# A change to a kernel

A Trainium2 kernel in Tile for eight cores. Each change is traced through the code before it is run; then its result is given, and at the end why.

## The inputs

From the reference program:

~~~python
D_MODEL = 1024
BATCH = 1
SEQ = 512
DEPTH = 2
MEM_LEN = 256
D_FF = 2816
D_CONV = 512
CONV_WIDTH = 31
D_SGU = 512
SGU_GROUPS = 4
SGU_CHUNK = 128
SGU_GROUP_DIM = D_SGU // SGU_GROUPS
NSA_HEADS = 8
NSA_KV_GROUPS = 2
NSA_HEADS_PER_GROUP = NSA_HEADS // NSA_KV_GROUPS
NSA_HEAD_DIM = 64
CMP_LEN = 32
CMP_STRIDE = 16
SEL_BLOCK = 64
TOP_N = 16
WINDOW = 512
Q_BLOCK = 128
X_HEADS = 4
X_HEAD_DIM = 128
N_BRANCHES = 3
NEG_INF = -1e30
FORCE_SCORE = 1e4
EPS = 1e-6
COLS_CONV = 2 * D_CONV
COLS_SGU = 2 * D_SGU
COLS_Q = NSA_HEADS * NSA_HEAD_DIM
COLS_KV = 3 * 2 * NSA_KV_GROUPS * NSA_HEAD_DIM
COLS_NSA_GATE = NSA_HEADS * 3
COLS_MERGE = N_BRANCHES * D_MODEL
IN_COLS = COLS_CONV + COLS_SGU + COLS_Q + COLS_KV + COLS_NSA_GATE + COLS_MERGE
SPLITS = [COLS_CONV,
          COLS_CONV + COLS_SGU,
          COLS_CONV + COLS_SGU + COLS_Q,
          COLS_CONV + COLS_SGU + COLS_Q + COLS_KV,
          COLS_CONV + COLS_SGU + COLS_Q + COLS_KV + COLS_NSA_GATE]
~~~

The reference program's inputs, by name, type and shape, before any split over the cores:

~~~text
x: bfloat16 [1, 512, 1024]
mem: bfloat16 [1, 256, 1024]
norm_ffn1: bfloat16 [2, 1024]
ffn1_wi: bfloat16 [2, 1024, 5632]
ffn1_wo: bfloat16 [2, 2816, 1024]
norm_mix: bfloat16 [2, 1024]
w_in: bfloat16 [2, 1024, 6424]
conv_w: bfloat16 [2, 31, 512]
conv_b: bfloat16 [2, 512]
conv_ln_g: bfloat16 [2, 512]
conv_ln_b: bfloat16 [2, 512]
conv_out: bfloat16 [2, 512, 1024]
sgu_norm: bfloat16 [2, 512]
sgu_ws: bfloat16 [2, 4, 128, 128]
sgu_b: bfloat16 [2, 4, 128]
sgu_out: bfloat16 [2, 512, 1024]
nsa_q_norm: bfloat16 [2, 64]
nsa_k_norm: bfloat16 [2, 3, 64]
cmp_pe: bfloat16 [2, 2, 32, 64]
cmp_w1: bfloat16 [2, 2, 2048, 64]
cmp_w2: bfloat16 [2, 2, 64, 64]
nsa_out: bfloat16 [2, 512, 1024]
w_out: bfloat16 [2, 1024, 1024]
norm_xattn: bfloat16 [2, 1024]
mem_norm: bfloat16 [2, 1024]
xq: bfloat16 [2, 1024, 512]
xkv: bfloat16 [2, 1024, 1024]
xq_norm: bfloat16 [2, 128]
xk_norm: bfloat16 [2, 128]
xo: bfloat16 [2, 512, 1024]
norm_ffn2: bfloat16 [2, 1024]
ffn2_wi: bfloat16 [2, 1024, 5632]
ffn2_wo: bfloat16 [2, 2816, 1024]
~~~

## The kernel

This version passes the check below. Parts that the changes do not touch are left out, as marked.

~~~python
import ml_dtypes
import numpy as np
import concourse.bass as bass
from concourse import mybir
from concourse.kernels.custom_comms.mesh import (
    tile_mesh_allgather_device,
    tile_mesh_alltoall_device,
)
A = mybir.ActivationFunctionType
OP = mybir.AluOpType
AX = mybir.AxisListType
BF = mybir.dt.bfloat16
# ... lines 13 to 18 stand in the diff
TH = 256
TS = 32
EPS = 1e-6
# ... lines 22 to 35 left out
def _tables():
# ... lines 37 to 45 left out
    id2 = np.concatenate([np.eye(64), np.eye(64)], 0).astype(np.float32)
# ... lines 47 to 51 left out
        rows[h, 0] = sl * 256 * (pos // 256)
        rows[h, 1] = sl * (pos % 256)
    return tab, rows
# ... lines 55 to 61 stand in the diff
    pid = nc.sync.partition_id()
    pools = {}
    import contextlib
    with contextlib.ExitStack() as st:
        def sb(name, bufs=1):
            return st.enter_context(tc.sbuf_pool(name=name, bufs=bufs))
        cp = sb("const")
        wp = sb("weights")
        stp = sb("state")
        ap = sb("act", 1)
        xp = sb("xchg", 1)
        sm = sb("small", 2)
        rq = sb("rsqrt", 1)
        ps_mm = st.enter_context(tc.psum_pool(name="ps_mm", bufs=3))
        ps_s = st.enter_context(tc.psum_pool(name="ps_s", bufs=1))
# ... lines 77 to 83 stand in the diff
            return ps_x.tile([128, 512], F32, name=name, tag="sm")
        def small16(name, dt=HF):
            return ps_x.tile([128, 1024], dt, name=name, tag="sm")
        def rsq(out, x, eps, scale=1.0):
            P, n = out.shape[0], out.shape[1]
# ... lines 89 to 99 stand in the diff
        dma(out=tab[:], in_=tab_d[:, :])
        ident, dmask, triu = tab[:, 0:128], tab[:, 128:256], tab[:, 256:384]
        cmask, id2, validb = tab[:, 384:512], tab[:, 512:576], tab[:, 576:580]
# ... lines 103 to 119 left out
        gT = [{} for _ in range(L)]
        for l in range(L):
            for key, rws, width in (("a", G1R, 128), ("b", G2R, 64)):
# ... lines 123 to 132 left out
                pt = small16(f"gps{key}{l}", BF)
# ... lines 134 to 148 left out
            wi = wp.tile([128, 8, 704], BF, name=f"wi{which}_{l}", tag="wi", bufs=2)
            wo = wp.tile([128, 3, 1024], BF, name=f"wo{which}_{l}", tag="wo", bufs=2)
# ... lines 151 to 160 left out
        def load_mid(l):
            w = {}
            win = ins["w_in"]
            wch = wp.tile([128, 8, 704], BF, name=f"wch{l}", tag="wch")
            wtk = wp.tile([128, 8, 387], BF, name=f"wtk{l}", tag="wtk")
            def cols(dst, o, off, n):
                dma(out=dst[:, :, o:o + n], in_=win[l, :, bass.ds(off, n)].rearrange("(k p) n -> p k n", p=128))
            kv = 2560
            grp = (pid // 4) * 64
            cols(wtk, 0, pid * 64 + 2048, 64)
            cols(wtk, 64, grp + kv + 2 * 128, 64)
            cols(wtk, 128, grp + kv + 4 * 128, 64)
            cols(wtk, 192, pid * 3 + 3328, 3)
            cols(wtk, 195, grp + kv + 3 * 128, 64)
# ... lines 175 to 190 stand in the diff
            dma(out=pe[:], in_=ins["cmp_pe"][l].rearrange("i l d -> (i l) d"))
            cwr = wp.tile([16, 128], BF, name=f"cwr{l}", tag="cwr")
            V.memset(cwr[:], 0.0)
            dma(out=cwr[0:15, :].rearrange("i (e c) -> i e c", e=2), in_=ins["conv_w"][l, 0:30, :].rearrange("(i e) c -> i e c", e=2))
            dma(out=cwr[15:16, 0:64], in_=ins["conv_w"][l, 30:31, :])
            wsr = wp.tile([128, 128], BF, name=f"wsr{l}", tag="wsr")
            dma(out=wsr[:], in_=ins["sgu_ws"][l, bass.ds(pid // 2, 1)].rearrange("a t s -> (a t) s"))
            sbr = wp.tile([1, 128], BF, name=f"sbr{l}", tag="sbr")
# ... lines 199 to 206 stand in the diff
            for i, nm in enumerate(("conv_out", "sgu_out", "nsa_out", "xo")):
                t_ = w3[:, i] if i < 3 else xo[:]
                for kk in range(0, 4, 2):
                    dma(out=t_[:, kk:kk + 2, :], in_=ins[nm][l, kk * 128:(kk + 2) * 128, :].rearrange("(k p) n -> p k n", p=128))
                w[nm] = t_
            wout = wp.tile([128, 8, 1024], BF, name=f"wout{l}", tag="wout")
            for kk in range(0, 8, 2):
                dma(out=wout[:, kk:kk + 2, :], in_=ins["w_out"][l, kk * 128:(kk + 2) * 128, :].rearrange("(k p) n -> p k n", p=128))
            w["w_out"] = wout
            xq = wp.tile([128, 8, 512], BF, name=f"xq{l}", tag="xq")
            for kk in range(0, 8, 4):
                dma(out=xq[:, kk:kk + 4, :], in_=ins["xq"][l, kk * 128:(kk + 4) * 128, :].rearrange("(k p) n -> p k n", p=128))
            w["xq"] = xq
        def prep_mid(l, w):
            pt = small16(f"cwps{l}", BF)
            PE.transpose(pt[:, 0:16], w["cwr"][:, :], ident[:16, :16])
            cwT = wp.tile([128, 16], F32, name=f"cwT{l}", tag="cwT")
# ... lines 224 to 230 stand in the diff
            wsT = wp.tile([128, 128], BF, name=f"wsT{l}", tag="wsT")
            V.tensor_tensor(wsT[:], pt[:, 0:128], triu, op=OP.mult)
# ... lines 233 to 246 stand in the diff
        kcT = stp.tile([66, 32], HF, name="kcT")
        V.memset(qT[64:66, :], 1.0)
        qA = stp.tile([128, T], HF, name="qA")
        kA = [stp.tile([128, T], HF, name=f"kA{i}") for i in range(2)]
        kcA = stp.tile([128, 32], HF, name="kcA")
        for i in range(2):
            dma(out=kT[i][64:66, :], in_=rows_d[bass.ds(pid, 1), :, 0:512].rearrange("a r n -> (a r) n"))
# ... lines 254 to 260 stand in the diff
        wffn[0, 1] = load_ffn(0, 1)
        for h in range(2):
            pt = small16(f"xps{h}", BF)
            for ct in range(8):
# ... lines 265 to 273 stand in the diff
                mm(p[:, 0:TS], ones_d[:], sq[:, ct, :], ct == 0, ct == 7)
            rs = sm.tile([128, TS], F32, name="rs", tag="rs")
            rsq(rs[:], p[:, 0:TS], EPS)
            def view(t_):
                return t_[:].rearrange("p (t c) -> p c t", c=8) if tok else t_[:].rearrange("p (c t) -> p c t", c=8)
# ... lines 279 to 282 left out
            V.tensor_tensor(hg[:], hg[:], bc(rs[:], 1, [128, 8, TS]), op=OP.mult)
            S.copy(view(n), hg[:])
            nl = xp.tile([128, 8 * TS], HF, name="nshl", tag=f"nshl{h}")
            V.tensor_tensor(view(nl), hg[:], view(n), op=OP.subtract)
            return n, nl
# ... lines 288 to 307 stand in the diff
                    for k in range(8):
                        for i, n_ in enumerate(na):
# ... lines 310 to 316 stand in the diff
                    V.tensor_tensor(hh[:sz, m, :], u[:sz], p[:sz, TH:2 * TH], op=OP.mult)
                else:
                    V.tensor_tensor(u[:sz], u[:sz], p[:sz, TH:2 * TH], op=OP.mult)
                    S.copy(hh[:sz, m, :], u[:sz])
                    V.tensor_tensor(hs[1][:sz, m, :], u[:sz], hh[:sz, m, :], op=OP.subtract)
            if hl:
                ys, yr = xl[h]
            else:
                ys = xp.tile([128, 8, 8, TS], HF, name="ys", tag=f"ys{h}")[:]
                yr = xp.tile([128, 8, 8 * TS], HF, name="yr", tag=f"yr{h}")[:]
            for cp_ in range(4):
                p = bank("fyp")
                for e in range(2):
                    ct = 2 * cp_ + e
                    for m, (o, sz) in enumerate(MT):
                        for i, h_ in enumerate(hs):
                            mm(p[:, e * TH:(e + 1) * TH], wo[:sz, m, ct * 128:(ct + 1) * 128], h_[:sz, m, :],
                               m == 0 and i == 0, m == 2 and i == len(hs) - 1)
                dst = ys[:, :, 2 * cp_:2 * cp_ + 2, :].rearrange("p s c t -> p c s t")
                srcp = p[:, :].rearrange("p (c s t) -> p c s t", c=2, s=8)
                if cp_ % 2 == 0:
# ... lines 338 to 344 stand in the diff
                    V.tensor_tensor(yr[:, 0:w_], yr[:, 0:w_], yr[:, w_:2 * w_], op=OP.add)
                V.scalar_tensor_tensor(hf, yr[:, 0], 0.25, hf, op0=OP.mult, op1=OP.add)
            else:
                p = small("yrp")
# ... lines 349 to 351 left out
        def mix_gates(h, na, w):
            gs = mixs[h][:, 0]
            for b in range(3):
                p = bank("gp")
                for k in range(8):
# ... lines 357 to 363 stand in the diff
            S.activation(x2[:P, 0:n], x, A.Square)
            inner = ap.tile([128, 256], F32, name="gin", tag="u", bufs=2)
            V.scalar_tensor_tensor(inner[:P, 0:n], x2[:P, 0:n], 1.0 / 0.044715, x, op0=OP.add, op1=OP.mult)
            th = x2
# ... lines 368 to 380 left out
        def mix_in(l, h, na, w):
            r = {}
            t0 = h * TH
# ... lines 384 to 387 left out
            gate = sm.tile([128, 2, 3], F32, name="gate", tag=f"gate{h}")
            vg = ap.tile([128, 2, 64], F32, name="vg", tag=f"vg{h}")
            vss = sm.tile([128, 2], F32, name="vss", tag=f"vss{h}")
            for j in range(2):
                tt = 2 * h + j
# ... lines 393 to 396 left out
                sq = ap.tile([128, 3, 64], F32, name="qsq", tag="qsq")
# ... lines 398 to 406 left out
                if tt == 0:
                    V.tensor_tensor(gate[:, j, 0:1], gate[:, j, 0:1], validb[:, 0:1], op=OP.mult)
                S.copy(vtk[:, tt].rearrange("p a d -> p (a d)"), p[:, 195:323])
                gelu2(vg[:, j, :], p[:, 323:387], 128, 64)
                vsq = ap.tile([128, 64], F32, name="vsq", tag="vsq")
# ... lines 412 to 418 stand in the diff
                pt = small("qkps")
                for j in range(2):
                    PE.transpose(pt[:64, j * 128:(j + 1) * 128], qk[:, j, i, :], id32[:])
                put_qk(dst, dA, cs, pt[:64, 0:256], gain, hl, i == 0)
            pa = bank("pa")
            for e in range(2):
# ... lines 425 to 435 stand in the diff
                    mm(pu[:64, 0:TH], w["ch"][:, k, 256:320], n_[:, :, k], k == 0 and i == 0, k == 7 and i == nn - 1)
            ug = ap.tile([64, TH], F32, name="ug", tag=f"ug{h}")
            gelu2(ug[:], pu[:64, 0:TH], 64, TH)
            r["ug"] = ug
            return r
        def mix_branch(l, h, r, w):
            g = gT[l]
            t0 = h * TH
# ... lines 444 to 459 stand in the diff
            for i in range(2):
                mm(pk[:nb, i * 64:(i + 1) * 64], hb[:, i, 0:nb], w["cw2"][:, i, :])
            V.tensor_scalar(vc[h][:nb, :], pk[:nb, 64:128], 0.5, None, op0=OP.mult)
# ... lines 463 to 469 left out
            pt = small("kcps")
# ... lines 471 to 473 left out
            for j in range(2):
                tt = 2 * h + j
                ln = (tt + 1) * 128
                q_ = qT[:, tt * 128:(tt + 1) * 128]
                ps = ps_s.tile([128, 2, 512], F32, name="sc", tag="sc")
# ... lines 479 to 485 left out
                if hl:
                    mm(pcs[:, 0:nbt], qA[:, tt * 128:(tt + 1) * 128], kcA[:, 0:nbt], False, False)
                mm(pcs[:, 0:nbt], ident, cmask[:, tt * 32:tt * 32 + nbt], False, True)
                nm = sm.tile([128, 3], F32, name="nm", tag="nm")
# ... lines 490 to 515 stand in the diff
                pTc = ap.tile([16, 2, 128], HF, name="pTcs", tag="pTcs", bufs=2)
                for hh_ in range(h + 1):
                    V.tensor_copy(pTc[:NBLK[hh_], hh_, :], ptc[:NBLK[hh_], hh_ * 128:(hh_ + 1) * 128])
                po = small("po")
                first = True
                for hh_ in range(h + 1):
                    mm(po[:64, 0:128], vc[hh_][:NBLK[hh_], :], pTc[:NBLK[hh_], hh_, :], first, False)
# ... lines 523 to 529 stand in the diff
                mm(pcv[:64, 0:TH], w["cdg"][:, i, :], hp[:, t0 + 2 * i:t0 + 2 * i + TH], i == 0, i == 15)
            V.tensor_scalar(bs[:, :, 0, :], pcv[:64, 0:TH].rearrange("p (s t) -> p s t", s=8), 0.5, g["conv_b"], op0=OP.mult, op1=OP.add)
            vst = sm.tile([128, 2], F32, name="vst", tag="vst")
            V.tensor_reduce(vst[:], r["vsa"][:].rearrange("p r j -> p j r"), axis=AX.X, op=OP.add)
# ... lines 534 to 536 left out
            for j in range(2):
                vn = ap.tile([128, 64], HF, name="vn", tag="vn", bufs=2)
                V.scalar_tensor_tensor(vn[:], r["vg"][:, j, :], vrs[:, j:j + 1], w["sgn"][:], op0=OP.mult, op1=OP.mult)
                mm(pm[:64, j * 128:(j + 1) * 128], vn[:], w["wsT"][:], True, False)
                mm(pm[:64, j * 128:(j + 1) * 128], ones_x[0:1, 0:64], w["sbr"][0:1, :], False, True)
            V.scalar_tensor_tensor(bs[:, :, 1, :], r["ug"][:].rearrange("p (s t) -> p s t", s=8), 0.5,
# ... lines 543 to 549 stand in the diff
            xc = br[:, :, 0, :]
# ... lines 551 to 561 stand in the diff
                mm(p2[:64, 0:TS], ones_c[0:64, 0:64], sq[:, r_, :], r_ == 0, r_ == 7)
            rs = sm.tile([64, TS], F32, name="lrs", tag="lrs")
            rsq(rs[:], p2[:64, 0:TS], EPS, 64.0)
            V.tensor_tensor(xm[:], xm[:], bc(rs[:], 1, [64, 8, TS]), op=OP.mult)
            V.tensor_tensor(xm[:], xm[:], bc(g["conv_ln_g"], 2, [64, 8, TS]), op=OP.mult)
# ... lines 567 to 580 stand in the diff
                    for k in range(4):
                        mm(p[:, ct * TS:(ct + 1) * TS], w[nm][:, k, ct * 128:(ct + 1) * 128], bx[:, b, k, :], k == 0, k == 3)
                V.scalar_tensor_tensor(ms[:, min(b, 1)], gv[:, :, b, :], 1.0, p[:, 0:8 * TS].rearrange("p (c t) -> p c t", c=8),
# ... lines 584 to 590 stand in the diff
                for k in range(8):
                    mm(p[:, ct * TS:(ct + 1) * TS], w["w_out"][:, k, ct * 128:(ct + 1) * 128], mb[:, k, :], k == 0, k == 7)
            hf = hT[h][:].rearrange("p c t -> p (c t)")
            V.scalar_tensor_tensor(hf, p[:, 0:8 * TS], 0.5, hf, op0=OP.mult, op1=OP.add)
        def xattn(l, h, w):
# ... lines 596 to 598 left out
            ns = [n_[:].rearrange("p (c t) -> p c t", c=8) for n_ in norm_shard(h, g["norm_xattn"], hl=hl) if n_ is not None]
            p = bank("xqp")
            for hd in range(4):
                for k in range(8):
# ... lines 603 to 619 stand in the diff
            s_ = small("xs")
            for hd in range(4):
                o_ = s_[hd * 32:(hd + 1) * 32, 0:256]
                c_ = slice(hd * TS, (hd + 1) * TS)
                mm(o_, qx[:, c_], KT[:, hd, :], True, not hl)
                if hl:
                    mm(o_, ql[:, c_], KT[:, hd, :], False, False)
# ... lines 627 to 649 stand in the diff
                for hd in range(4):
                    mm(py[:, ct * TS:(ct + 1) * TS], w["xo"][:, hd, ct * 128:(ct + 1) * 128], oT[:, hd * TS:(hd + 1) * TS], hd == 0, hd == 3)
            hf = hT[h][:].rearrange("p c t -> p (c t)")
            V.tensor_tensor(hf, py[:, 0:8 * TS], hf, op=OP.add)
        mem = [None, None]
# ... lines 655 to 661 stand in the diff
            memr = sc2[:, 0:2048].rearrange("p (m d) -> p m d", m=2)
# ... lines 663 to 676 stand in the diff
            for m in range(2):
                V.tensor_scalar(memn[:, m, :], memr[:, m, :], mrs[:, m:m + 1], None, op0=OP.mult)
            for c4 in range(0, 8, 2):
                pt = small("memps")
                for c in range(2):
                    for m in range(2):
                        PE.transpose(pt[:, c * 256 + m * 128:c * 256 + (m + 1) * 128], memn[:, m, (c4 + c) * 128:(c4 + c + 1) * 128], id32[:])
# ... lines 684 to 706 stand in the diff
                    rs = ap.tile([128, 256], F32, name="kmrs", tag="u", bufs=2)
                    for c in range(2):
                        rsq(rs[:, c * 128:(c + 1) * 128], p2[:, c * 128:(c + 1) * 128], 128 * EPS, 64.0)
                    V.scalar_tensor_tensor(rs[:], src, gT[l]["xqk"][:, 1:2], rs[:], op0=OP.mult, op1=OP.mult)
# ... lines 711 to 713 left out
                for m in range(2):
                    pt = small("vmps")
# ... lines 716 to 719 left out
        lo_t = wp.tile([128, 2, 8, 8 * TS], HF, name="nlo", tag="wi", bufs=2)
        na = [ag_norm(h, gT[0]["norm_ffn1"], lo=lo_t) for h in range(2)]
        xs3 = wp.tile([128, 6, 2048], BF, name="xscr3", tag="w3")
        xs1 = wp.tile([128, 2, 2048], BF, name="xscr1", tag="xo")
# ... lines 724 to 772 stand in the diff
~~~

## The check

Each version is built for the chip and then run in the instruction-level simulator with its race detector on. The run must end, and the outputs must be finite and agree with the reference within bounds. A version can fail by a data race, a semaphore race, a deadlock, NaN or inf, wrong values, a read of memory that it has not written, or a refusal by the build. The simulator fills memory that was never written with NaN and refuses most reads of bytes that still belong to an earlier tile. Tile gives a tile its slot at its first write; tiles of one tag take their slots in the order in which the code first writes them, while other ready work may be reordered; a deadlock over slots is found when the kernel is built.

## Change 1, to the kernel above

~~~diff
--- before.py
+++ after.py
@@ -13,6 +13,10 @@
 HF = mybir.dt.float16
 F32 = mybir.dt.float32
 I32 = mybir.dt.int32
+RS_M = 1.5856994809035072e9
+RS_A = -3.320374383509904
+RS_B = 4.953648754356055
+RS_S = 6.934214796974336
 RG = [list(range(8))]
 L = 2
 T = 512
@@ -55,7 +59,14 @@
 def kernel(tc, ins, outs):
     nc = tc.nc
     V, S, PE, G = nc.vector, nc.scalar, nc.tensor, nc.gpsimd
-    dma = nc.sync.dma_start
+    gate = [None]
+    def dma(out, in_):
+        i_ = nc.sync.dma_start(out=out, in_=in_)
+        if gate[0] is not None:
+            tc.add_manual_dep(i_.ins, gate[0].ins.name,
+                              mybir.DependencyInfo(mybir.DependencyClass.Sync, mybir.DependencyReason.DATA),
+                              reason="weight loads yield to the first exchange")
+        return i_
     tab_np, rows_np = _tables()
     tab_d = nc.inline_tensor(tab_np.astype(ml_dtypes.bfloat16), name="tabs")
     rows_d = nc.inline_tensor(rows_np.astype(np.float16), name="alibi_rows")
@@ -77,7 +88,7 @@
         ps_t = st.enter_context(tc.psum_pool(name="ps_t", bufs=1))
         ps_x = st.enter_context(tc.psum_pool(name="ps_x", bufs=2))
         def mm(out, lhsT, rhs, start=True, stop=True):
-            PE.matmul(out, lhsT=lhsT, rhs=rhs, start=start, stop=stop)
+            return PE.matmul(out, lhsT=lhsT, rhs=rhs, start=start, stop=stop)
         def bank(name):
             return ps_mm.tile([128, 512], F32, name=name, tag="mm")
         def small(name, dt=F32):
@@ -89,11 +100,13 @@
             xe = rq.tile([128, n], F32, name="rqx", tag=f"rqx{n}")[:P]
             t_ = rq.tile([128, n], F32, name="rqt", tag=f"rqt{n}")[:P]
             V.tensor_scalar(xe, x, scale, eps, op0=OP.mult, op1=OP.add)
-            V.tensor_scalar(out.bitcast(I32), xe.bitcast(I32), -0.5, float(0x5F3759DF), op0=OP.mult, op1=OP.add)
-            for _ in range(2):
-                V.scalar_tensor_tensor(t_, out, -0.5, out, op0=OP.mult, op1=OP.mult)
-                V.tensor_tensor(t_, t_, xe, op=OP.mult)
-                V.scalar_tensor_tensor(out, t_, 1.5, out, op0=OP.add, op1=OP.mult)
+            V.tensor_scalar(out.bitcast(I32), xe.bitcast(I32), -0.5, RS_M, op0=OP.mult, op1=OP.add)
+            V.scalar_tensor_tensor(t_, out, RS_S, out, op0=OP.mult, op1=OP.mult)
+            V.tensor_tensor(t_, t_, xe, op=OP.mult)
+            V.scalar_tensor_tensor(t_, t_, RS_A, t_, op0=OP.add, op1=OP.mult)
+            V.scalar_tensor_tensor(out, t_, RS_B, out, op0=OP.add, op1=OP.mult)
+        def ST(h):
+            return h
         def bc(ap_, axis, shape):
             return ap_.unsqueeze(axis).to_broadcast(shape)
         tab = cp.tile([128, 4 * 128 + 64 + 4], BF, name="tab")
@@ -175,16 +188,13 @@
             cols(wtk, 259, grp + kv + 5 * 128, 64)
             cols(wtk, 323, pid * 64 + 1536, 64)
             cols(wch, 0, grp + kv, 64)
-            cols(wch, 64, pid * 64, 64)
-            cols(wch, 128, grp + kv + 128, 64)
+            cols(wch, 64, grp + kv + 128, 64)
+            cols(wch, 128, pid * 64, 64)
             cols(wch, 192, pid * 64 + 512, 64)
             cols(wch, 256, pid * 64 + 1024, 64)
             for b in range(3):
                 cols(wch, 320 + b * 128, pid * 128 + 3352 + b * 1024, 128)
             w["ch"], w["tk"] = wch, wtk
-            cw1 = wp.tile([64, 2, 32, 64], BF, name=f"cw1_{l}", tag="cw1")
-            for i in range(2):
-                dma(out=cw1[:, i], in_=ins["cmp_w1"][l, i].rearrange("(l d) j -> d l j", d=64))
             cw2 = wp.tile([64, 2, 64], BF, name=f"cw2_{l}", tag="cw2")
             dma(out=cw2[:], in_=ins["cmp_w2"][l].rearrange("i j d -> j i d"))
             pe = wp.tile([64, 64], BF, name=f"pe{l}", tag="pe")
@@ -199,8 +209,13 @@
             dma(out=sbr[:], in_=ins["sgu_b"][l, bass.ds(pid // 2, 1), :])
             sgn = wp.tile([128, 64], BF, name=f"sgn{l}", tag="sgn")
             dma(out=sgn[:], in_=ins["sgu_norm"][l:l + 1, :].to_broadcast([128, 64]))
-            w.update(cw1=cw1, cw2=cw2, pe=pe, cwr=cwr, wsr=wsr, sbr=sbr, sgn=sgn)
+            w.update(cw2=cw2, pe=pe, cwr=cwr, wsr=wsr, sbr=sbr, sgn=sgn)
             return w
+        def load_cw1(l, w):
+            cw1 = wp.tile([128, 32, 64], BF, name=f"cw1_{l}", tag="cw1")
+            for i in range(2):
+                dma(out=cw1[i * 64:(i + 1) * 64], in_=ins["cmp_w1"][l, i].rearrange("(l d) j -> d l j", d=64))
+            w["cw1"] = cw1
         def load_mid_b(l, w):
             w3 = wp.tile([128, 3, 4, 1024], BF, name=f"w3_{l}", tag="w3")
             xo = wp.tile([128, 4, 1024], BF, name=f"xo{l}", tag="xo")
@@ -224,7 +239,7 @@
             V.tensor_copy(cwT[:], pt[:, 0:16])
             cdg = wp.tile([128, 16, 64], BF, name=f"cdg{l}", tag="cdg")
             for i in range(16):
-                G.tensor_scalar(cdg[:, i, :], id2, cwT[:, i:i + 1], None, op0=OP.mult)
+                V.tensor_scalar(cdg[:, i, :], id2, cwT[:, i:i + 1], None, op0=OP.mult)
             w["cdg"] = cdg
             pt = small16(f"wsps{l}", BF)
             PE.transpose(pt[:, 0:128], w["wsr"][:, :], ident)
@@ -233,14 +248,16 @@
             w["wsT"] = wsT
             pt = small16(f"peps{l}", BF)
             PE.transpose(pt[:64, 0:64], w["pe"][:, :], ident[:64, :64])
-            peT = wp.tile([64, 64], BF, name=f"peT{l}", tag="peT")
-            V.tensor_copy(peT[:], pt[:64, 0:64])
-            pb = small(f"pebps{l}")
+            peT = wp.tile([128, 32], BF, name=f"peT{l}", tag="peT")
+            for i in range(2):
+                V.tensor_copy(peT[i * 64:(i + 1) * 64], pt[:64, i * 32:(i + 1) * 32])
+            pb = [small(f"pebps{l}{i}") for i in range(2)]
             for i in range(2):
                 for q in range(32):
-                    mm(pb[:64, i:i + 1], w["cw1"][:, i, q, :], peT[:, i * 32 + q:i * 32 + q + 1], q == 0, q == 31)
+                    mm(pb[i][:64, 0:1], w["cw1"][i * 64:(i + 1) * 64, q, :], peT[i * 64:(i + 1) * 64, q:q + 1], q == 0, q == 31)
             peb = wp.tile([64, 2], F32, name=f"peb{l}", tag="peb")
-            V.tensor_copy(peb[:], pb[:64, 0:2])
+            for i in range(2):
+                V.tensor_copy(peb[:, i:i + 1], pb[i][:64, 0:1])
             w["peb"] = peb
         qT = stp.tile([66, T], HF, name="qT")
         kT = [stp.tile([66, T], HF, name=f"kT{i}") for i in range(2)]
@@ -254,7 +271,7 @@
         dma(out=kcT[64:66, :], in_=rows_d[bass.ds(pid, 1), :, 512:544].rearrange("a r n -> (a r) n"))
         hp = stp.tile([128, 544], HF, name="hp")
         V.memset(hp[:], 0.0)
-        kvc = stp.tile([64, 2, T], HF, name="kvc")
+        kvc = stp.tile([128, T], HF, name="kvc")
         vtk = stp.tile([128, 4, 2, 64], HF, name="vtk")
         vc = [stp.tile([16, 64], HF, name=f"vc{h}") for h in range(2)]
         wffn = {}
@@ -265,9 +282,9 @@
                 PE.transpose(pt[:, ct * TS:(ct + 1) * TS], xin[h][:, ct * 128:(ct + 1) * 128], ident[:TS, :TS])
             V.tensor_copy(hT[h][:].rearrange("p c t -> p (c t)"), pt[:, 0:8 * TS])
         def norm_shard(h, g, tok=False, hl=False):
-            sq = ap.tile([128, 8, TS], HF, name="sq", tag="sq")
+            sq = ap.tile([128, 8, TS], HF, name="sq", tag=f"sq{h}")
             S.activation(sq[:], hT[h][:], A.Square, scale=0.125)
-            hg = ap.tile([128, 8, TS], F32, name="hg", tag="hg")
+            hg = ap.tile([128, 8, TS], F32, name="hg", tag=f"hg{h}")
             V.tensor_tensor(hg[:], hT[h][:], bc(g, 2, [128, 8, TS]), op=OP.mult)
             p = small("nps")
             for ct in range(8):
@@ -288,20 +305,21 @@
         def ag_norm(h, g, tok=False, lo=None):
             n, nl = norm_shard(h, g, tok, lo is not None)
             na = xp.tile([128, 8, 8 * TS], HF, name="nall", tag=f"nall{h}")
-            tile_mesh_allgather_device(tc, na[:], n[:], "R P F -> S P R F", replica_groups=RG)
+            tile_mesh_allgather_device(tc, na[:], n[:], "R P F -> S P R F", replica_groups=RG, stream=ST(h))
             res = [na[:]]
             if lo is not None:
-                tile_mesh_allgather_device(tc, lo[:, h], nl[:], "R P F -> S P R F", replica_groups=RG)
+                tile_mesh_allgather_device(tc, lo[:, h], nl[:], "R P F -> S P R F", replica_groups=RG, stream=ST(h))
                 res.append(lo[:, h])
             if tok:
                 return [r.rearrange("p r (t c) -> p (r t) c", c=8) for r in res]
             return [r.rearrange("p r (c t) -> p r c t", c=8) for r in res]
+        first = []
         def ffn(h, na, wi, wo, xl=None):
             hl = xl is not None
             hh = ap.tile([128, 3, TH], HF, name="hh", tag=f"hh{h}")
             hs = [hh]
             if hl:
-                hs.append(ap.tile([128, 3, TH], HF, name="hhl", tag="pr", bufs=2))
+                hs.append(xp.tile([128, 3, TH], HF, name="hhl", tag=f"ys{h}"))
             for m, (o, sz) in enumerate(MT):
                 p = bank("ffp")
                 for half in range(2):
@@ -310,7 +328,8 @@
                             mm(p[:sz, half * TH:(half + 1) * TH], wi[:, k, half * 352 + o:half * 352 + o + sz],
                                n_[:, :, k, :], k == 0 and i == 0, k == 7 and i == len(na) - 1)
                 th = ap.tile([128, TH], F32, name="th", tag="th", bufs=2)
-                S.activation(th[:sz], p[:sz, 0:TH], A.Tanh, scale=0.5)
+                i_ = S.activation(th[:sz], p[:sz, 0:TH], A.Tanh, scale=0.5)
+                first.append(i_)
                 u = ap.tile([128, TH], F32, name="u", tag="u", bufs=2)
                 V.scalar_tensor_tensor(u[:sz], th[:sz], 1.0, p[:sz, 0:TH], op0=OP.add, op1=OP.mult)
                 if not hl:
@@ -338,7 +357,7 @@
                     S.copy(dst, srcp)
                 else:
                     V.tensor_copy(dst, srcp)
-            tile_mesh_alltoall_device(tc, yr, ys.rearrange("p s c t -> p s (c t)"), replica_groups=RG)
+            tile_mesh_alltoall_device(tc, yr, ys.rearrange("p s c t -> p s (c t)"), replica_groups=RG, stream=ST(h))
             hf = hT[h][:].rearrange("p c t -> p (c t)")
             if hl:
                 for w_ in (4, 2, 1):
@@ -357,7 +376,7 @@
                     mm(p[:, 0:TH], w["ch"][:, k, 320 + b * 128:448 + b * 128], na[0][:, :, k], k == 0, k == 7)
                 S.activation(gs[:, :, b, :], p[:, 0:TH].rearrange("p (s t) -> p s t", s=8), A.Tanh, scale=0.5)
             gr = mixr[h][:, 0]
-            tile_mesh_alltoall_device(tc, gr, gs.rearrange("p s b t -> p s (b t)"), replica_groups=RG)
+            tile_mesh_alltoall_device(tc, gr, gs.rearrange("p s b t -> p s (b t)"), replica_groups=RG, stream=ST(h))
             return gr
         def gelu2(out, x, P, n):
             x2 = ap.tile([128, 256], F32, name="gx2", tag="th", bufs=2)
@@ -412,7 +431,7 @@
                 S.activation(vsq[:], vg[:, j, :], A.Square, accum_out=vss[:, j:j + 1])
             r["gate"] = gate
             vsa = xp.tile([128, 8, 2], F32, name="vsa", tag=f"vsa{h}")
-            tile_mesh_allgather_device(tc, vsa[:], vss[:], "R P F -> S P R F", replica_groups=RG)
+            tile_mesh_allgather_device(tc, vsa[:], vss[:], "R P F -> S P R F", replica_groups=RG, stream=ST(h))
             r["vg"], r["vsa"] = vg, vsa
             cs = slice(t0, t0 + TH)
             for i, (dst, dA, gain) in enumerate(((qT, qA, g["nsa_q_norm"]), (kT[0], kA[0], g["kg8"][:, 1:2]), (kT[1], kA[1], g["kg8"][:, 2:3]))):
@@ -425,11 +444,11 @@
                 for k in range(8):
                     for i, n_ in enumerate(na):
                         mm(pa[:, e * TH:(e + 1) * TH], w["ch"][:, k, e * 128:(e + 1) * 128], n_[:, :, k], k == 0 and i == 0, k == 7 and i == nn - 1)
-            S.copy(kvc[:, :, t0:t0 + TH], pa[0:64, :].rearrange("p (e t) -> p e t", e=2))
+            S.copy(kvc[:, t0:t0 + TH], pa[:, 0:TH])
             th = ap.tile([128, TH], F32, name="cth", tag="u", bufs=2)
-            S.activation(th[64:128], pa[64:128, TH:2 * TH], A.Tanh, scale=0.5)
-            V.scalar_tensor_tensor(hp[0:64, 30 + t0:30 + t0 + TH], th[64:128], 1.0, pa[64:128, 0:TH], op0=OP.add, op1=OP.mult)
-            V.scalar_tensor_tensor(hp[64:128, 29 + t0:29 + t0 + TH], th[64:128], 1.0, pa[64:128, 0:TH], op0=OP.add, op1=OP.mult)
+            S.activation(th[0:64], pa[64:128, TH:2 * TH], A.Tanh, scale=0.5)
+            V.scalar_tensor_tensor(hp[0:64, 30 + t0:30 + t0 + TH], th[0:64], 1.0, pa[0:64, TH:2 * TH], op0=OP.add, op1=OP.mult)
+            V.scalar_tensor_tensor(hp[64:128, 29 + t0:29 + t0 + TH], th[0:64], 1.0, pa[0:64, TH:2 * TH], op0=OP.add, op1=OP.mult)
             pu = bank("pu")
             for k in range(8):
                 for i, n_ in enumerate(na):
@@ -444,16 +463,16 @@
             bs = mixs[h][0:64, 1]
             hl = l == 0
             nb, b0 = NBLK[h], BLK0[h]
-            pc = small("cps")
+            pc = [small(f"cps{i}") for i in range(2)]
             for i in range(2):
                 for q in range(32):
                     st_ = 16 * b0 + q
-                    mm(pc[:64, i * 32:i * 32 + nb], w["cw1"][:, i, q, :], kvc[:, i, st_:st_ + 16 * (nb - 1) + 1:16], q == 0, q == 31)
+                    mm(pc[i][:64, 0:nb], w["cw1"][i * 64:(i + 1) * 64, q, :], kvc[i * 64:(i + 1) * 64, st_:st_ + 16 * (nb - 1) + 1:16], q == 0, q == 31)
             hid = sm.tile([64, 2, 16], F32, name="hid", tag="hid")
             cth = sm.tile([64, 2, 16], F32, name="cmt", tag="cmt")
             hb = sm.tile([64, 2, 16], HF, name="hb", tag="hb")
             for i in range(2):
-                V.tensor_scalar(hid[:, i, 0:nb], pc[:64, i * 32:i * 32 + nb], w["peb"][:, i:i + 1], None, op0=OP.add)
+                V.tensor_scalar(hid[:, i, 0:nb], pc[i][:64, 0:nb], w["peb"][:, i:i + 1], None, op0=OP.add)
                 S.activation(cth[:, i, 0:nb], hid[:, i, 0:nb], A.Tanh, scale=0.5)
                 V.scalar_tensor_tensor(hb[:, i, 0:nb], cth[:, i, 0:nb], 1.0, hid[:, i, 0:nb], op0=OP.add, op1=OP.mult)
             pk = small("ckp")
@@ -490,26 +509,26 @@
                 V.tensor_reduce(nm[:, 1:3], ps[:, :, 0:ln], axis=AX.X, op=OP.max, negate=True)
                 V.tensor_reduce(nm[:, 0:1], pcs[:, 0:nbt], axis=AX.X, op=OP.max, negate=True)
                 su = sm.tile([128, 3], F32, name="su", tag="su")
-                pr = ap.tile([128, 2, 512], HF, name="pr", tag="pr", bufs=2)
+                pr = [ap.tile([128, 512], HF, name="pr", tag="pr", bufs=3) for _ in range(2)]
                 prc = ap.tile([128, 32], HF, name="prc", tag="prc", bufs=2)
                 S.activation(prc[:, 0:nbt], pcs[:, 0:nbt], A.Exp, bias=nm[:, 0:1], accum_out=su[:, 0:1])
                 for i in range(2):
-                    S.activation(pr[:, i, 0:ln], ps[:, i, 0:ln], A.Exp, bias=nm[:, 1 + i:2 + i], accum_out=su[:, 1 + i:2 + i])
+                    S.activation(pr[i][:, 0:ln], ps[:, i, 0:ln], A.Exp, bias=nm[:, 1 + i:2 + i], accum_out=su[:, 1 + i:2 + i])
                 ws = sm.tile([128, 3], F32, name="ws", tag="ws")
                 V.reciprocal(ws[:], su[:])
                 V.tensor_tensor(ws[:], ws[:], r["gate"][:, j, :], op=OP.mult)
                 dg = ap.tile([128, 3, 128], HF, name="dg", tag="dg", bufs=2)
                 for i in range(3):
                     V.tensor_scalar(dg[:, i, :], ident, ws[:, i:i + 1], None, op0=OP.mult)
-                pTs = ap.tile([128, 2, 512], HF, name="pTs", tag="pTs", bufs=2)
+                pTs = [ap.tile([128, 512], HF, name="pTs", tag="pTs", bufs=3) for _ in range(2)]
                 for i in range(2):
                     pt2 = ps_t.tile([128, 512], F32, name="pT", tag="pT")
                     for s_ in range(tt + 1):
-                        mm(pt2[:, s_ * 128:(s_ + 1) * 128], pr[:, i, s_ * 128:(s_ + 1) * 128], dg[:, 1 + i, :])
+                        mm(pt2[:, s_ * 128:(s_ + 1) * 128], pr[i][:, s_ * 128:(s_ + 1) * 128], dg[:, 1 + i, :])
                     if i == 0:
-                        V.tensor_copy(pTs[:, i, 0:ln], pt2[:, 0:ln])
+                        V.tensor_copy(pTs[i][:, 0:ln], pt2[:, 0:ln])
                     else:
-                        S.copy(pTs[:, i, 0:ln], pt2[:, 0:ln])
+                        S.copy(pTs[i][:, 0:ln], pt2[:, 0:ln])
                 ptc = small("pTc")
                 for hh_ in range(h + 1):
                     mm(ptc[:NBLK[hh_], hh_ * 128:(hh_ + 1) * 128], prc[:, BLK0[hh_]:BLK0[hh_] + NBLK[hh_]], dg[:, 0, :])
@@ -523,7 +542,7 @@
                     first = False
                 for i in range(2):
                     for s_ in range(tt + 1):
-                        mm(po[:64, 0:128], vtk[:, s_, i, :], pTs[:, i, s_ * 128:(s_ + 1) * 128], False, i == 1 and s_ == tt)
+                        mm(po[:64, 0:128], vtk[:, s_, i, :], pTs[i][:, s_ * 128:(s_ + 1) * 128], False, i == 1 and s_ == tt)
                 S.copy(bs[:, 4 * j:4 * j + 4, 2, :], po[:64, 0:128].rearrange("p (s t) -> p s t", s=4))
             pcv = bank("pcv")
             for i in range(16):
@@ -543,7 +562,7 @@
                                    pm[:64, 0:TH].rearrange("p (s t) -> p s t", s=8), op0=OP.mult, op1=OP.mult)
             br = mixr[h][0:64, 1].rearrange("p r (b t) -> p r b t", b=3)
             tile_mesh_alltoall_device(tc, mixr[h][0:64, 1], bs.rearrange("p s b t -> p s (b t)"),
-                                      replica_groups=RG)
+                                      replica_groups=RG, stream=ST(h))
             return br
         def mix_out(l, h, br, gr, w):
             g = gT[l]
@@ -551,11 +570,11 @@
             p = small("lnp")
             for r_ in range(8):
                 mm(p[:64, 0:TS], ones_c[0:64, 0:64], br[:, r_, 0, :], r_ == 0, r_ == 7)
-            xm = ap.tile([64, 8, TS], F32, name="xm", tag="hg")
+            xm = ap.tile([64, 8, TS], F32, name="xm", tag=f"hg{h}")
             mu = sm.tile([64, TS], F32, name="mu", tag="mu")
             V.tensor_copy(mu[:], p[:64, 0:TS])
             V.tensor_tensor(xm[:], xc, bc(mu[:], 1, [64, 8, TS]), op=OP.subtract)
-            sq = ap.tile([64, 8, TS], HF, name="lsq", tag="sq")
+            sq = ap.tile([64, 8, TS], HF, name="lsq", tag=f"sq{h}")
             S.activation(sq[:], xm[:], A.Square, scale=0.125)
             p2 = small("lnp2")
             for r_ in range(8):
@@ -567,14 +586,14 @@
             V.tensor_tensor(xm[:], xm[:], bc(g["conv_ln_b"], 2, [64, 8, TS]), op=OP.add)
             th = ap.tile([64, 8, TS], F32, name="lth", tag="th", bufs=2)
             S.activation(th[:], xm[:], A.Tanh, scale=0.5)
-            bx = ap.tile([128, 3, 4, TS], HF, name="bx", tag="bx")
+            bx = ap.tile([128, 3, 4, TS], HF, name="bx", tag=f"bx{h}")
             for e in range(2):
                 V.scalar_tensor_tensor(bx[e * 64:(e + 1) * 64, 0], th[:, e::2, :], 1.0, xm[:, e::2, :], op0=OP.add, op1=OP.mult)
                 for b in range(1, 3):
                     eng = S.copy if e == 0 else V.tensor_copy
                     eng(bx[e * 64:(e + 1) * 64, b], br[:, e::2, b, :])
             gv = gr.rearrange("p c (b t) -> p c b t", b=3)
-            ms = ap.tile([128, 2, 8, TS], F32, name="ms", tag="ms")
+            ms = ap.tile([128, 2, 8, TS], F32, name="ms", tag=f"ms{h}")
             for b, nm in enumerate(("conv_out", "sgu_out", "nsa_out")):
                 p = bank("yp")
                 for ct in range(8):
@@ -584,7 +603,7 @@
                                        op0=OP.add, op1=OP.mult)
                 if b == 1:
                     V.scalar_tensor_tensor(ms[:, 0], ms[:, 0], 0.5, ms[:, 1], op0=OP.mult, op1=OP.add)
-            mb = ap.tile([128, 8, TS], HF, name="mb", tag="mb")
+            mb = ap.tile([128, 8, TS], HF, name="mb", tag=f"mb{h}")
             V.tensor_tensor(mb[:], ms[:, 0], ms[:, 1], op=OP.add)
             p = bank("wop")
             for ct in range(8):
@@ -603,17 +622,17 @@
                     for i, n_ in enumerate(ns):
                         mm(p[:, hd * TS:(hd + 1) * TS], w["xq"][:, k, hd * 128:(hd + 1) * 128], n_[:, k, :],
                            k == 0 and i == 0, k == 7 and i == len(ns) - 1)
-            sq = ap.tile([128, 128], HF, name="xsq", tag="xsq")
+            sq = ap.tile([128, 128], HF, name="xsq", tag=f"xsq{h}")
             S.activation(sq[:], p[:, 0:128], A.Square, scale=0.125)
             p2 = small("xn")
             mm(p2[:, 0:128], ones_x[:], sq[:])
             rs = sm.tile([128, 128], F32, name="xrs", tag="xrs")
             rsq(rs[:], p2[:, 0:128], 128 * EPS, 64.0)
-            qx = ap.tile([128, 128], HF, name="qx", tag="qx")
+            qx = ap.tile([128, 128], HF, name="qx", tag=f"qx{h}")
             if hl:
                 V.scalar_tensor_tensor(rs[:], p[:, 0:128], g["xqk"][:, 0:1], rs[:], op0=OP.mult, op1=OP.mult)
                 S.copy(qx[:], rs[:])
-                ql = ap.tile([128, 128], HF, name="ql", tag="ql")
+                ql = ap.tile([128, 128], HF, name="ql", tag=f"ql{h}")
                 V.tensor_tensor(ql[:], rs[:], qx[:], op=OP.subtract)
             else:
                 V.scalar_tensor_tensor(qx[:], p[:, 0:128], g["xqk"][:, 0:1], rs[:], op0=OP.mult, op1=OP.mult)
@@ -627,23 +646,23 @@
                     mm(o_, qx[:, c_], KL[:, hd, :], False, True)
             nm = sm.tile([128, 1], F32, name="xnm", tag="xnm")
             V.tensor_reduce(nm[:], s_[:, 0:256], axis=AX.X, op=OP.max, negate=True)
-            pr = ap.tile([128, 256], HF, name="xpr", tag="xpr")
+            pr = ap.tile([128, 256], HF, name="xpr", tag=f"xpr{h}")
             su = sm.tile([128, 1], F32, name="xsu", tag="xsu")
             S.activation(pr[:], s_[:, 0:256], A.Exp, bias=nm[:], accum_out=su[:])
             ri = sm.tile([128, 1], F32, name="xri", tag="xri")
             V.reciprocal(ri[:], su[:])
-            dg = ap.tile([128, 128], HF, name="xdg", tag="xdg")
+            dg = ap.tile([128, 128], HF, name="xdg", tag=f"xdg{h}")
             V.tensor_scalar(dg[:], ident, ri[:], None, op0=OP.mult)
             pt = small("xpt")
             for m in range(2):
                 mm(pt[:, m * 128:(m + 1) * 128], pr[:, m * 128:(m + 1) * 128], dg[:])
-            pT = ap.tile([128, 256], HF, name="xpT", tag="xpT")
+            pT = ap.tile([128, 256], HF, name="xpT", tag=f"xpT{h}")
             V.tensor_copy(pT[:], pt[:, 0:256])
             po = small("xo")
             for hd in range(4):
                 for m in range(2):
                     mm(po[:, hd * TS:(hd + 1) * TS], VM[:, m, hd, :], pT[:, m * 128 + hd * TS:m * 128 + (hd + 1) * TS], m == 0, m == 1)
-            oT = ap.tile([128, 128], HF, name="xoT", tag="xoT")
+            oT = ap.tile([128, 128], HF, name="xoT", tag=f"xoT{h}")
             V.tensor_copy(oT[:], po[:, 0:128])
             py = bank("xyp")
             for ct in range(8):
@@ -655,7 +674,7 @@
         def mem_prep():
             sc = wp.tile([128, 8, 1024], BF, name="memscr", tag="wout")
             sc2 = wp.tile([128, 4096], BF, name="memscr2", tag="xq")
-            sc3 = wp.tile([128, 4096], BF, name="memscr3", tag="cw1")
+            sc3 = wp.tile([128, 2048], BF, name="memscr3", tag="cw1")
             memn = sc[:, 0:4].rearrange("p a n -> p (a n)").bitcast(F32).rearrange("p (m d) -> p m d", m=2)
             kva = sc[:, 0:4].rearrange("p a n -> p (a n)").bitcast(F32).rearrange("p (r m) -> p r m", r=8)
             mT = sc[:, 4:8].rearrange("p a n -> p (a n)").bitcast(F32).rearrange("p (c m) -> p c m", c=8)
@@ -663,14 +682,12 @@
             mlo = sc2[:, 0:2048].bitcast(HF).rearrange("p (c m) -> p c m", c=8)
             mhi = sc2[:, 2048:4096].bitcast(HF).rearrange("p (c m) -> p c m", c=8)
             xkvs = [sc3[:, 1024 * l:1024 * (l + 1)].rearrange("p (k n) -> p k n", k=8) for l in range(L)]
-            kvs = sc3[:, 2048:2560].bitcast(F32)
-            mf = sc3[:, 2560:3072].bitcast(F32)
             dma(out=memr, in_=ins["mem"][0].rearrange("(m p) d -> p m d", p=128))
             for l in range(L):
                 dma(out=xkvs[l], in_=ins["xkv"][l].rearrange("(k p) n -> p k n", p=128))
             mss = sm.tile([128, 2], F32, name="mss", tag="mss")
             for m in range(2):
-                sq = ap.tile([128, 1024], BF, name="memsq", tag="pTs", bufs=2)
+                sq = xp.tile([128, 1024], BF, name="memsq", tag=f"yr{m}")
                 S.activation(sq[:], memr[:, m, :], A.Square, accum_out=mss[:, m:m + 1])
             mrs = sm.tile([128, 2], F32, name="mrs", tag="mrs")
             rsq(mrs[:], mss[:], EPS, 1.0 / 1024)
@@ -684,23 +701,24 @@
                 S.copy(mT[:, c4:c4 + 2, :].rearrange("p c m -> p (c m)"), pt[:, 0:512])
             for l in range(L):
                 for c in range(8):
-                    G.tensor_scalar(mf, mT[:, c, :], gT[l]["mem_norm"][:, c:c + 1], None, op0=OP.mult)
-                    G.tensor_copy(mhi[:, c, :], mf)
+                    gm = gT[l]["mem_norm"][:, c:c + 1]
+                    S.activation(mhi[:, c, :], mT[:, c, :], A.Copy, scale=gm)
                     if l == 0:
-                        G.tensor_tensor(mlo[:, c, :], mf, mhi[:, c, :], op=OP.subtract)
+                        V.scalar_tensor_tensor(mlo[:, c, :], mT[:, c, :], gm, mhi[:, c, :], op0=OP.mult, op1=OP.subtract)
                 p = small("kvp")
                 mm_ = [mhi, mlo] if l == 0 else [mhi]
                 for k in range(8):
                     for i, m_ in enumerate(mm_):
                         mm(p[:, 0:256], xkvs[l][:, k, :], m_[:, k, :], k == 0 and i == 0, k == 7 and i == len(mm_) - 1)
-                S.copy(kvs, p[:, 0:256])
-                tile_mesh_allgather_device(tc, kva, kvs, "R P F -> S P R F", replica_groups=RG)
+                kvs = ap.tile([128, 256], F32, name="kvs", tag="th", bufs=2)
+                S.copy(kvs[:], p[:, 0:256])
+                tile_mesh_allgather_device(tc, kva, kvs[:], "R P F -> S P R F", replica_groups=RG, stream=None)
                 KT = stp.tile([128, 4, 256], HF, name=f"KT{l}")
                 KL = stp.tile([128, 4, 256], HF, name=f"KL{l}") if l == 0 else None
                 VM = stp.tile([128, 2, 4, 128], HF, name=f"VM{l}")
                 for hd in range(4):
                     src = kva[:, hd, :]
-                    sq = ap.tile([128, 256], HF, name="kmsq", tag="pTs", bufs=2)
+                    sq = ap.tile([128, 256], HF, name="kmsq", tag="pTs", bufs=3)
                     S.activation(sq[:], src, A.Square, scale=0.125)
                     p2 = small("kmn")
                     mm(p2[:, 0:256], ones_x[:], sq[:])
@@ -724,49 +742,70 @@
         fl = [xs3[:, 0:2], xs3[:, 2:4], xs3[:, 4:6], xs1[:]]
         fl = [f.rearrange("p a n -> p (a n)").bitcast(F32) for f in fl]
         xl = [(fl[2 * h].rearrange("p (s c t) -> p s c t", s=8, c=8), fl[2 * h + 1].rearrange("p (s n) -> p s n", s=8)) for h in range(2)]
-        mem_prep()
-        wm = load_mid(0)
-        for l in range(L):
-            if l > 0:
-                na = [ag_norm(h, gT[l]["norm_ffn1"]) for h in range(2)]
-            for h in range(2):
-                ffn(h, na[h], *wffn[l, 1], xl=xl if l == 0 else None)
+        wm = [None, None]
+        rr, gr, br, mixs, mixr = [None] * 2, [None] * 2, [None] * 2, [None] * 2, [None] * 2
+        def f1(l, h):
+            ffn(h, na[h], *wffn[l, 1], xl=xl if l == 0 else None)
+            if (l, h) == (0, 0):
+                gate[0] = first[0]
+                wm[0] = load_mid(0)
+            na[h] = ag_norm(h, gT[l]["norm_mix"], True, lo=lo_t if l == 0 else None)
+        def m1(l, h):
+            mixs[h] = xp.tile([128, 2, 8, 3, TS], HF, name="mixs", tag=f"ys{h}")
+            mixr[h] = xp.tile([128, 2, 8, 3 * TS], HF, name="mixr", tag=f"yr{h}")
+            rr[h] = mix_in(l, h, na[h], wm[l])
+            gr[h] = mix_gates(h, na[h], wm[l])
+        def m2(l, h):
+            br[h] = mix_branch(l, h, rr[h], wm[l])
+        def m3(l, h):
+            mix_out(l, h, br[h], gr[h], wm[l])
+            xattn(l, h, wm[l])
+            na[h] = ag_norm(h, gT[l]["norm_ffn2"])
+        def f2(l, h):
+            ffn(h, na[h], *wffn[l, 2])
             if l == 0:
-                load_mid_b(0, wm)
-            prep_mid(l, wm)
-            na = [ag_norm(h, gT[l]["norm_mix"], True, lo=lo_t if l == 0 else None) for h in range(2)]
-            mixs = [xp.tile([128, 2, 8, 3, TS], HF, name="mixs", tag=f"ys{h}") for h in range(2)]
-            mixr = [xp.tile([128, 2, 8, 3 * TS], HF, name="mixr", tag=f"yr{h}") for h in range(2)]
-            rr = [None, None]
-            gr = [None, None]
-            br = [None, None]
-            for h in range(2):
-                rr[h] = mix_in(l, h, na[h], wm)
-                gr[h] = mix_gates(h, na[h], wm)
-            if l == 0:
+                na[h] = ag_norm(h, gT[1]["norm_ffn1"])
+            else:
+                final(h)
+        def hook(name, l):
+            if (name, l) == ("f1", 0):
+                load_mid_b(0, wm[0])
                 wffn[0, 2] = load_ffn(0, 2)
+            elif (name, l) == ("m1", 0):
                 wffn[1, 1] = load_ffn(1, 1)
-            for h in range(2):
-                br[h] = mix_branch(l, h, rr[h], wm)
-            for h in range(2):
-                mix_out(l, h, br[h], gr[h], wm)
-                xattn(l, h, wm)
-            if l == 0:
-                wm = load_mid(1)
-                load_mid_b(1, wm)
-            na = [ag_norm(h, gT[l]["norm_ffn2"]) for h in range(2)]
-            for h in range(2):
-                ffn(h, na[h], *wffn[l, 2])
-            if l == 0:
+            elif (name, l) == ("m2", 0):
+                wm[1] = load_mid(1)
+                load_cw1(1, wm[1])
+            elif (name, l) == ("m3", 0):
+                load_mid_b(1, wm[1])
+            elif (name, l) == ("f2", 0):
+                prep_mid(1, wm[1])
                 wffn[1, 2] = load_ffn(1, 2)
-        for h in range(2):
-            hb = ap.tile([128, 8, TS], BF, name="hbf", tag="sq")
+        def final(h):
+            hb = ap.tile([128, 8, TS], BF, name="hbf", tag=f"sq{h}")
             V.tensor_copy(hb[:], hT[h][:])
             oo = xp.tile([TS, 1024], BF, name="oo", tag=f"nall{h}")
             pt = small16("ops", BF)
             for ct in range(8):
                 PE.transpose(pt[:TS, ct * 128:(ct + 1) * 128], hb[:, ct, :], ident)
-            V.tensor_copy(oo[:], pt[:TS, :])
+            S.copy(oo[:], pt[:TS, :])
             oa = wp.tile([TS, 8, 1024], BF, name="oa", tag=("wout", "w3")[h])
-            tile_mesh_allgather_device(tc, oa[:], oo[:], "R P F -> S P R F", replica_groups=RG)
+            tile_mesh_allgather_device(tc, oa[:], oo[:], "R P F -> S P R F", replica_groups=RG, stream=ST(h))
             dma(out=outs[0][0, h * TH:(h + 1) * TH, :].rearrange("(r p) d -> p r d", p=TS), in_=oa[:])
+        seq = [(nm, f, l) for l in range(L) for nm, f in (("f1", f1), ("m1", m1), ("m2", m2), ("m3", m3), ("f2", f2))]
+        LAG = 1
+        for i in range(len(seq) + LAG):
+            if i < len(seq):
+                nm, f, l = seq[i]
+                if (nm, l) == ("m3", 0):
+                    pass
+                f(l, 0)
+            if i >= LAG:
+                nm, f, l = seq[i - LAG]
+                f(l, 1)
+                hook(nm, l)
+            if i == 0:
+                mem_prep()
+                load_cw1(0, wm[0])
+                gate[0] = None
+                prep_mid(0, wm[0])
~~~

### Trace

1. The diff, hunk by hunk.
 - `RS_M`..`RS_S` constants; `rsq` becomes one higher-order correction over `rqx`/`rqt`.
 - `dma` becomes a wrapper that can add a dependency on `gate[0]`.
 - `mm` returns nothing new that is used; `ST(h)` gives collectives a `stream`.
 - `wch` columns 64..191 are swapped; `cw1` becomes `[128, 32, 64]`, loaded by `load_cw1`.
 - `cdg` moves from G to V; `peT`, `pb`, `kvc`, `pc` are split by `i` over partition halves.
 - Tags `sq, hg, bx, ms, mb, xsq, qx, ql, xpr, xdg, xpT, xoT` become per `h`; `hhl` moves to `ys{h}`.
 - `pr`, `pTs` become two tiles with 3 slots; `memsq` moves to `yr{m}`; `kvs` to `th`.
 - `mhi`/`mlo` move from G to S and V; the main loop becomes a skewed pipeline with `LAG = 1`, hooks and `final`.

2. `rsq`. Does the new formula approximate 1/sqrt? The magic falls from 1597463007 by about 11.76e6, or 1.40 in units of 2^23, so w = y·sqrt(x) lies around 0.378. At w = 0.378, t = 6.934·w² = 0.991 and t² - 3.320t + 4.954 = 2.6455; times w gives 1.0000. At w = 0.365 the product is about 0.9999, at 0.39 about 0.99997. The error stays near 1e-4 or below, under an fp16 rounding. Values hold.

3. Column swap. `wch` now holds k-cmp at 0, v-cmp at 64, conv a at 128, conv gate at 192. With e = 0, `pa[:, 0:TH]` has k in rows 0-63 and v in 64-127, which `S.copy(kvc[:, t0:t0 + TH], pa[:, 0:TH])` stores. With e = 1, rows 0-63 are a and rows 64-127 the gate. `S.activation(th[0:64], pa[64:128, TH:2 * TH], ...)` takes the gate, and the products use `pa[0:64, TH:2 * TH]`. Each consumer reads its own columns, and the two-input instructions pair one SBUF with one PSUM operand.

4. Row tiles. i = 0 uses partitions 0-63 and i = 1 uses 64-127, so two row tiles of the array may run together. Can they write one bank? The Trainium skill's PSUM page makes that a collision. `pc = [small(f"cps{i}") for i in range(2)]` and the two `pebps` tiles give each its own 2 KiB bank, and `ps_x` has 2 slots. The later `pk` waits until a `pc` has been read by its `hid` add; no consumer of `pc` needs `pk`. `peT[64:128]` comes from `pt[:64, 32:64]`, the second `pe` block, matching `cw1[64:128]`.

5. Skewed order: 10 entries in `seq`, i from 0 to 10. i = 0: f1(0,0), `mem_prep`, `load_cw1`, `prep_mid(0)`. i = 1: m1(0,0), f1(0,1), hook. i = 2: m2(0,0), m1(0,1). i = 5: f1(1,0), f2(0,1), `prep_mid(1)`. i = 6: m1(1,0), f1(1,1). i = 9: f2(1,0) with `final(0)`, m3(1,1). i = 10: f2(1,1) with `final(1)`. `wm[1]` is loaded at i = 3 and 4, prepared at 5 and first used at 6; each half's `na` is set one stage before use.

6. m2(0,0) now precedes m1(0,1). Does it read second-half state? Convolution i = 15 reads `hp[:, 30:286]`. Rows 64-127 hold token t at 29 + t, so column 285 is token 256, not yet written by m1. `V.memset(hp[:], 0.0)` wrote it, and its weight is zero because `cwr` is cleared and row 15 receives only columns 0:64. In layer 1 the column is finite old data times zero. Attention reads `ln = (tt + 1) * 128` columns and `vtk` up to `tt`, at most 256 tokens for h = 0.

7. `kvc` for h = 0 reads up to `16*(nb-1) + 31`. With 15 blocks that is 255, inside the first half; with 16 it would be 271. The definitions of `NBLK` and `BLK0` are left out. The 31 blocks that fit in 512 tokens, and causality for tokens below 256, agree with 15 and 16, but the printed lines do not settle it.

8. Slots of `wi` (2): `wi01`, `lo_t`, then `wi02` at i = 1 after f1(0,1), the last reader of `wi01`. `wi11` at i = 2 follows m1(0,1), the last reader of `lo_t`. `wi12` at i = 5 follows f2(0,1). `w3`/`xo` scratch serves f1(0,1), then `load_mid_b(0)` follows at i = 1. `sc3` under `cw1` is 2048 elements, the same as `cw1`, and `load_cw1` follows `mem_prep`. `memsq` takes `yr0`/`yr1` before `mixr`; layer 0's first ffn uses `xl`, so those are free.

9. `final(0)` puts `oa` under `wout` at i = 9, before m3(1,1) is written, yet m3(1,1) still reads `wout1`. Is this a cycle? `oa` waits for the release of `wout1`, hence for `mix_out(1,1)`. That function needs `br[1]` from i = 8, the h = 1 tags and temporary PSUM. `final(0)` frees its `ops` bank with `S.copy(oo[:], pt[:TS, :])` without `oa`. `mix_out` contains no collective; its `wout` matmuls come before m3's gather. Other ready work may pass, so the wait resolves. `final(1)` uses `w3` after its last reader.

10. `pr` with 3 slots: j = 0 takes two, j = 1 takes the third and then the first after its matmuls. Those need `dg` and `ps_t`, none behind j = 1. `pTs` drains into `po` likewise. `hhl` and `mixs` under `ys{h}` follow in stage order.

11. Space: the doubled tags add 512+1024+768+2048+512+256·5+512·2 = 7168 bytes. `pr` and `pTs` save 2048, `cw1` 4096, `kvc` 1024, `peT` 64. The net is -64 bytes, so the former fit stays.

12. `gate`: `first[0]` is the Tanh of ffn(0,0), written before `load_mid(0)`; that Tanh needs only `na` and `wffn[0,1]`, loaded earlier with no gate. No cycle. The local `gate` in `mix_in` and `first` in `mix_branch` shadow nothing used there.

13. `mhi` by `A.Copy` with a `[128,1]` scale: the skill's ScalarE page allows a per-partition scale. `mlo` subtracts the rounded `mhi` from the same product, so the split is preserved. `kvs` in `th` is 256 fp32, the size of that slot. Tile orders the aliased views as accesses to one tile.

14. Weighed: no certain fault appears. The riskiest new access is `oa` on `wout` ahead of m3(1,1), closed by the absence of any dependence of `mix_out(1,1)` on `final(0)`. The residual doubts are the hidden `NBLK` and the behaviour of `stream` in the collective helpers. The forecast is a pass.

Verdict before the run: it passes the check (chance of passing: 77 in 100).

### Result

The version passed the check.

## Why change 1 passed

A near version deadlocked:

~~~text
concourse.bass_interp.DeadlockException: Deadlock detected!
Tile w3_0_924 (needed by I-926, InstDMACopy from kernel.py::64) is waiting for a slot of tag 'w3' of pool 'weights' (bufs=1); all of that tag's slots are held by xscr3_330.
Tile xscr1_331 (needed by I-1434, InstRemoteDMABroadcastHostgenTriggerAnt from custom_comms/mesh.py::135) is waiting for a slot of tag 'xo' of pool 'weights' (bufs=1); all of that tag's slots are held by xo0_925.
Tile cw2_1_2655 (needed by I-2656, InstDMACopy from kernel.py::64) is waiting for a slot of tag 'cw2' of pool 'weights' (bufs=1); all of that tag's slots are held by cw2_0_537.
[cut]
~~~

From that version to this one (the hunks that bear on the fault; 2 others are left out):

~~~diff
--- before.py
+++ after.py
@@ -212,9 +212,10 @@
             w.update(cw2=cw2, pe=pe, cwr=cwr, wsr=wsr, sbr=sbr, sgn=sgn)
             return w
-        def load_mid_b(l, w):
+        def load_cw1(l, w):
             cw1 = wp.tile([128, 32, 64], BF, name=f"cw1_{l}", tag="cw1")
             for i in range(2):
                 dma(out=cw1[i * 64:(i + 1) * 64], in_=ins["cmp_w1"][l, i].rearrange("(l d) j -> d l j", d=64))
             w["cw1"] = cw1
+        def load_mid_b(l, w):
             w3 = wp.tile([128, 3, 4, 1024], BF, name=f"w3_{l}", tag="w3")
             xo = wp.tile([128, 4, 1024], BF, name=f"xo{l}", tag="xo")
@@ -768,4 +770,5 @@
         def hook(name, l):
             if (name, l) == ("f1", 0):
+                load_mid_b(0, wm[0])
                 wffn[0, 2] = load_ffn(0, 2)
             elif (name, l) == ("m1", 0):
@@ -773,4 +776,5 @@
             elif (name, l) == ("m2", 0):
                 wm[1] = load_mid(1)
+                load_cw1(1, wm[1])
             elif (name, l) == ("m3", 0):
                 load_mid_b(1, wm[1])
@@ -803,5 +807,5 @@
             if i == 0:
                 mem_prep()
-                load_mid_b(0, wm[0])
+                load_cw1(0, wm[0])
                 gate[0] = None
                 prep_mid(0, wm[0])
~~~

The easiest place to break is the order in which layer 0's `w3` and `xo` slots are first written. Both tags sit in `weights`, whose default is one buffer. They first hold `xscr3` and `xscr1`, the exchange scratch `xl`: `f1(0, 0)` uses `xscr3` alone and `f1(0, 1)` uses both.

The near version called `load_mid_b(0, wm[0])` at `i == 0`, right after `mem_prep()`. That puts the first write of `xo0` before `f1(0, 1)`, which is written at `i = 1` and first writes `xscr1`, since h = 1 uses `fl[2]` and `fl[3] = xs1`. Tiles of one tag take slots in code order of their first writes, so `xo0` took the slot: "Tile xscr1_331 ... all of that tag's slots are held by xo0_925". `w3_0` waited for `xscr3`, which `f1(0, 1)` still needed, while `f1(0, 1)` waited for `xo`, whose holder is read only in the mixer stages behind it.

Here the hook after `f(l, 1)` issues the load: `if (name, l) == ("f1", 0): load_mid_b(0, wm[0])`. At `i == 0` `load_cw1(0, wm[0])` stands in its place; its tag's earlier holder, `memscr3`, is used only in `mem_prep`. The `cw2` line in the message likely follows from the same stall.

On a chip. No chip run of this version is shown, and a pass in the simulator leaves that open.

The trace in hindsight. Step 8 decided it: `w3`/`xo` scratch "serves f1(0,1), then `load_mid_b(0)` follows at i = 1". That is the line the near version lacks, though the step did not say that `xscr1` is first written only in f1(0,1).

Step 1: "`mm` returns nothing new that is used" is loose but true, as no printed call uses the result. Step 1 is wrong that `pb` and `pc` are split over partition halves: each becomes two PSUM tiles, both used on rows 0-63, as step 4 has them.

Step 2's "about 0.9999" at w = 0.365 recomputes to 0.99998; its bound holds.

Step 11's terms recount to 7168 added and 7232 saved, net -64, but omit the `kvs` and `hhl` moves, which reuse existing tags; the sum holds.

Step 14's "the absence of any dependence" is too broad: `lnp` and `lnp2` of `mix_out(1, 1)` share the two `sm` slots of `ps_x` with the earlier `ops` of `final(0)`. Step 9 has it right: `ops` is freed without `oa`, so no circle closes.

Step 7 rested on left-out `NBLK`, and step 14 left open `stream` in the unseen collective helpers; the pass shows no fault from either in the simulator.

To carry over. When a single-buffer slot is shared by scratch and a later weight load and stages are skewed, check that the load's first write is coded after the scratch's last user, including a scratch tile first written only in the second half.
